# A change to a kernel

A Trainium2 kernel in raw Bass. Each change is traced through the code before it is run; then its result is given, and at the end why.

## The inputs

From the reference program:

~~~python
D_MODEL = 1024
BATCH = 1
SEQ = 2048
DEPTH = 1
D_LRU = D_MODEL // 2
D_CM = D_MODEL - D_LRU
D_MIX = D_LRU + D_CM
LRU_HEADS = 8
LRU_HEAD_DIM = D_LRU // LRU_HEADS
CM_GROUPS = 8
CONV_SHORT = 4
CONV_LONG = 31
LRU_C = 8.0
D_FF = ((8 * D_MODEL + 3 * 256 - 1) // (3 * 256)) * 256
D_IN = 2 * D_LRU + 2 * D_CM
EPS = 1e-6
kernel_name = "hymba_style_rglru_conformer_hybrid"
_drawn_inputs = setup_inputs
def setup_inputs(seed: int = 0) -> dict:
    key = jax.random.key(seed)
    ks = jax.random.split(key, 24)
    f32 = jnp.float32
    def nrm(k, shape, fan_in, scale=1.0):
        return jax.random.normal(k, shape, f32) * (scale * fan_in ** -0.5)
    def gain(k, shape):
        return 1.0 + 0.05 * jax.random.normal(k, shape, f32)
    def bias(k, shape):
        return 0.02 * jax.random.normal(k, shape, f32)
    u = jax.random.uniform(ks[9], (DEPTH, D_LRU), f32, 0.9, 0.999)
    a0 = u ** (1.0 / LRU_C)
    lru_lambda = jnp.log(a0) - jnp.log1p(-a0)
    return {
        "x": jax.random.normal(ks[0], (BATCH, SEQ, D_MODEL), f32),
        "norm_mix": gain(ks[1], (DEPTH, D_MODEL)),
        "w_in": nrm(ks[2], (DEPTH, D_MODEL, D_IN), D_MODEL),
        "conv4_w": nrm(ks[3], (DEPTH, CONV_SHORT, D_LRU), CONV_SHORT),
        "conv4_b": bias(ks[4], (DEPTH, D_LRU)),
        "gate_a_w": nrm(ks[5], (DEPTH, LRU_HEADS, LRU_HEAD_DIM, LRU_HEAD_DIM), LRU_HEAD_DIM),
        "gate_a_b": bias(ks[6], (DEPTH, D_LRU)),
        "gate_x_w": nrm(ks[7], (DEPTH, LRU_HEADS, LRU_HEAD_DIM, LRU_HEAD_DIM), LRU_HEAD_DIM),
        "gate_x_b": bias(ks[8], (DEPTH, D_LRU)),
        "lru_lambda": lru_lambda,
        "dw31_w": nrm(ks[10], (DEPTH, CONV_LONG, D_CM), CONV_LONG),
        "dw31_b": bias(ks[11], (DEPTH, D_CM)),
        "cm_ln_g": gain(ks[12], (DEPTH, D_CM)),
        "cm_ln_b": bias(ks[13], (DEPTH, D_CM)),
        "out_norm_lru": gain(ks[14], (DEPTH, D_LRU)),
        "out_norm_cm": gain(ks[15], (DEPTH, D_CM)),
        "w_out": nrm(ks[16], (DEPTH, D_MIX, D_MODEL), D_MIX, 0.5),
        "norm_ffn": gain(ks[17], (DEPTH, D_MODEL)),
        "w_gate": nrm(ks[18], (DEPTH, D_MODEL, D_FF), D_MODEL),
        "w_up": nrm(ks[19], (DEPTH, D_MODEL, D_FF), D_MODEL),
        "w_down": nrm(ks[20], (DEPTH, D_FF, D_MODEL), D_FF, 0.5),
        "norm_final": gain(ks[21], (D_MODEL,)),
    }
def setup_inputs(seed=0):
    import zlib
    import numpy as np
    out = dict(_drawn_inputs(seed))
    spreads = {}
    factors = {'gate_a_b': 8.0,
     'gate_x_b': 8.0,
     'dw31_b': 4.316,
     'cm_ln_g': 2.988,
     'cm_ln_b': 8.0,
     'out_norm_lru': 4.092,
     'out_norm_cm': 3.473,
     'norm_ffn': 3.088}
    for name, (base, spread) in spreads.items():
        noise = np.random.default_rng([zlib.crc32(name.encode()), seed]).standard_normal(out[name].shape)
        drawn = base * np.exp(spread * noise) if base else spread * noise
        out[name] = __import__('jax').numpy.asarray(drawn.astype(out[name].dtype))
    for name, factor in factors.items():
        out[name] = (out[name] * factor).astype(out[name].dtype)
    return out
~~~

## The kernel

This version passes the check below. Parts that the changes do not touch are left out, as marked.

~~~python
from contextlib import ExitStack
import concourse.bass as bass
from concourse import mybir
ALU = mybir.AluOpType
ACT = mybir.ActivationFunctionType
F32 = mybir.dt.float32
F32R = mybir.dt.float32r
BF16 = mybir.dt.bfloat16
P = 128
TILE = 512
KIB = 1024
EPS = 1e-6
LRU_C = 8.0
SCRATCH = 1024
def hybrid_block(nc, x, norm_mix, w_in, conv4_w, conv4_b, gate_a_w, gate_a_b, gate_x_w, gate_x_b,
                 lru_lambda, dw31_w, dw31_b, cm_ln_g, cm_ln_b, out_norm_lru, out_norm_cm,
                 w_out, norm_ffn, w_gate, w_up, w_down, norm_final, out):
    S, D = x.shape[1], x.shape[2]
    CH = conv4_b.shape[1]
    NJ = CH // P
    KD = D // P
    F = w_gate.shape[2]
    TAPS4, TAPS31 = conv4_w.shape[1], dw31_w.shape[1]
    HALF = 2 * TILE
    NH = S // HALF
    NS = HALF // TILE
    NT = S // P
    TPH = HALF // P
    UNITS = NH * NJ
    PPAIRS = 2 * UNITS
    FI = F // P // 2
    WOQ = KD // 2
    HD = gate_a_w.shape[2]
# ... lines 34 to 42 left out
    R_DW, R_DWB = 0, TAPS31
    R_C4 = R_DWB + 1
    R_C4B = R_C4 + TAPS4
    R_BA, R_BX, R_LAM, R_LNG, R_LNB, R_ONL, R_ONC = range(R_C4B + 1, R_C4B + 8)
    NR = R_ONC + 1
    d_scr = nc.dram_tensor("d_scr", [NJ, P, S], F32).ap()
    y_scr = nc.dram_tensor("y_scr", [NJ, P, S], F32).ap()
    hhi_scr = nc.dram_tensor("hhi_scr", [P, KD, HALF], F32).ap()
    hlo_scr = nc.dram_tensor("hlo_scr", [P, KD, HALF], F32).ap()
    x2_scr = nc.dram_tensor("x2_scr", [TPH, P, D], F32).ap()
    with ExitStack() as ctx:
        base = (nc.sbuf_base + 63) // 64 * 64
        def at(name, shape, dt, offset):
            return nc.alloc_sbuf_tensor_at(name, shape, dt, offset=base + offset)
        def sem(name):
            return ctx.enter_context(nc.semaphore(name))
        h_hi = at("h_hi", [P, KD, HALF], F32R, 0)
        h_lo = at("h_lo", [P, KD, HALF], F32R, 32 * KIB)
        wo_hi = at("wo_hi", [P, KD, D], F32R, 0)
# ... lines 62 to 68 left out
        w_hi = [at(f"w_hi{s}", [P, 2, KD, P], F32R, (64 + 16 * s) * KIB) for s in range(2)]
        w_lo = [at(f"w_lo{s}", [P, 2, KD, P], F32R, (72 + 16 * s) * KIB) for s in range(2)]
# ... lines 71 to 79 left out
        w_raw = [at(f"w_raw{s}", [P, 2, KD, P], F32, (128 + 8 * s) * KIB) for s in range(2)]
# ... lines 81 to 106 left out
        def small(name, n, dt=F32):
            nonlocal o
            t = at(name, [P, n], dt, o)
            o += (4 * n + 31) // 32 * 32
            return t
# ... lines 112 to 127 left out
        def col(j, r):
            return par[:, j * NR + r:j * NR + r + 1]
        ps = [ctx.enter_context(nc.psum_tensor(f"ps{b}", [P, TILE], F32)) for b in range(4)]
        acc = ctx.enter_context(nc.psum_tensor("acc", [P, HALF], F32))
        ps += [acc[:, 0:TILE], acc[:, TILE:HALF]]
        ps += [ctx.enter_context(nc.psum_tensor(f"ps{b}", [P, TILE], F32)) for b in (6, 7)]
        ps = [b[:, :] for b in ps]
        f32 = lambda ap: ap.bitcast(F32)
        s_par = sem("par_loaded")
        s_gw = sem("gate_weights_loaded")
        s_gmix = sem("g_row_loaded")
        s_gfin = sem("gfin_loaded")
        s_init = sem("pool_constants")
        s_part = sem("par_transposed")
        s_parc = sem("par_copied")
        s_rate = sem("rate_ready")
        s_dve = sem("dve_step")
        s_act = sem("act_step")
        s_gws = sem("gate_weights_split")
        s_x = [sem(f"x_loaded{s}") for s in range(3)]
        s_std = sem("std_ready")
        s_xn = sem("x_normed")
        s_hhi = sem("h_hi_ready")
        s_hlo = sem("h_lo_ready")
        s_aux_done = [sem(f"aux_done{b}") for b in range(2)]
        s_rr = sem("r_ready")
        s_w = [sem(f"w_loaded{s}") for s in range(2)]
        s_whi = sem("w_hi_ready")
        s_wlo = sem("w_lo_ready")
        s_pair = [sem(f"pair_done{b}") for b in range(4)]
        s_free = [sem(f"pair_free{b}") for b in range(4)]
        s_tap0 = sem("tap0_done")
        s_prod = sem("short_products_ready")
        s_cadd = sem("short_taps_added")
        s_two = sem("two_minus_p_ready")
        s_conv4 = sem("conv4_done")
        s_chi = sem("c_hi_ready")
        s_clo = sem("c_lo_ready")
        s_glu = sem("glu_done")
        s_conv31 = sem("conv31_done")
        s_te = sem("tanh_and_exp_ready")
        s_p = sem("one_minus_a_ready")
        s_q = sem("a2_minus_one_ready")
        s_root = sem("root_ready")
        s_a = sem("a_ready")
        s_ir = sem("i_ready")
        s_ic = sem("ic_done")
        s_sic = sem("sqrt_times_ic")
        s_h = sem("scan_done")
        s_hl = sem("last_state_kept")
        s_fin = sem("unit_final")
        s_dst = [sem(f"d_stored{s}") for s in range(2)]
        s_yst = [sem(f"y_stored{s}") for s in range(2)]
        s_nld = [sem(f"norm_loaded{m}") for m in range(S // TILE)]
        s_fold = sem("chunks_summed")
        s_mean = sem("mean_done")
# ... lines 184 to 199 left out
        s_ylo = sem("y_lo_ready")
        s_out = [sem(f"out_bank_done{b}") for b in range(4)]
        s_outf = [sem(f"out_bank_read{b}") for b in range(4)]
        s_xr = [sem(f"residual_loaded{n}") for n in range(4)]
        s_tr = [sem(f"turned{b}") for b in range(2)]
        s_std2 = sem("std2_ready")
        s_hn = sem("hn_ready")
        s_h2hi = sem("h2_hi_ready")
        s_h2lo = sem("h2_lo_ready")
        s_h2st = [sem(f"h2_stored{n}") for n in range(2)]
        s_x2st = [sem(f"x2_stored{n}") for n in range(2)]
        s_wd = sem("w_down_loaded")
        s_wdhi = sem("wd_hi_ready")
        s_wdlo = sem("wd_lo_ready")
        s_fhi = sem("f_hi_ready")
        s_flo = sem("f_lo_ready")
        s_h2ld = [sem(f"h2_reloaded{st}") for st in range(NS)]
        s_x2ld = sem("x2_reloaded")
        s_fstd = sem("final_std")
        s_o = sem("out_row_ready")
        s_ost = [sem(f"out_stored{n}") for n in range(2)]
        HALVES = (1, 0)
        N0 = NJ + 1
        SCAN_AT, CENTRE_AT, LATE_AT = 22, 16, 27
        W_OUT_AT = (12, 14, 17, 19)
        CENTRE_AT_LAST, ROW0_AT = 16, 24
        X_NORM_AT = (7, 8, 9, 10, 12, 13, 14, 15)
        X_LO_AT = (9, 10, 11, 12, 14, 15, 16, 17)
        SCAN_AT_LAST = 11
        NORM_STEP = {2: 2, 3: 5}
        TURN_FIRST = {(1, 0, 0): 0, (1, 0, 4): 1, (1, 1, 0): 2, (1, 1, 4): 3}
        TURN_REST = {(0, 0, 1): 4, (0, 0, 5): 5, (0, 1, 1): 6, (0, 1, 5): 7}
        GATES_REST = (0, 0, 5)
        NORM_BETWEEN = (0, 1, 2)
        TURN_LAST = {(0, 0, 0): NT - 2, (0, 0, 7): NT - 1}
        def aux_x(g):
            return g if g < TPH else g + NS * (NJ - 1)
        def aux_g(u, st):
            return (TPH if u < NJ - 1 else NT) + NS * u + st
        FOLDS = [(0, "mean"), (0, "lru"), (0, "var"), (1, "var"), (1, "cm")]
        FOLDS += [(2, "mean"), (2, "var"), (2, "lru"), (3, "mean"), (2, "cm"), (3, "var"), (3, "lru"), (3, "cm")]
        def folded(m, what):
            return 2 * (FOLDS.index((m, what)) + 1)
        def yb(w):
            return w % 2 + 2 * (w // TPH)
        AUX_USES = NT + NS * UNITS
        def turned(w):
            if w < TPH:
                return t_hi[w % 2], t_lo[w % 2], slice(0, P)
            return h2_hi, h2_lo, slice((w - TPH) * P, (w - TPH + 1) * P)
        def w_out_gain(k):
            return col(k % NJ, R_ONL if k < NJ else R_ONC)
        block = ctx.enter_context(nc.Block())
        @block.sync
        def _(sp_):
            def load_pair_from(q, a, b):
                sp_.dma_start(w_raw[q % 2][:, 0], a).then_inc(s_w[q % 2], 16)
                sp_.dma_start(w_raw[q % 2][:, 1], b).then_inc(s_w[q % 2], 16)
            def load_pair(q):
                u, which = divmod(q, 2)
                j = u % NJ
                if q >= 2:
                    sp_.wait_ge(s_wlo, q - 1)
                c0 = 2 * CH * (1 - which) + j * P
                load_pair_from(q, w_in_r[:, :, c0:c0 + P], w_in_r[:, :, c0 + CH:c0 + CH + P])
            def load_x(g):
                if g >= 3:
                    sp_.wait_ge(s_aux_done[1], aux_x(g - 3) + 1)
                sp_.dma_start(xt[g % 3][:, :], xr[g]).then_inc(s_x[g % 3], 16)
            def store_d(u):
                h, j = divmod(u, NJ)
                sp_.wait_ge(s_conv31, u + 1)
                sp_.dma_start(d_scr[j, :, h * HALF:(h + 1) * HALF], dst[u % 2][:, :]).then_inc(s_dst[u % 2], 16)
            def store_y(u):
                h, j = divmod(u, NJ)
                sp_.wait_ge(s_fin, u + 1)
                sp_.dma_start(y_scr[j, :, h * HALF:(h + 1) * HALF], gel[u % 2][:, :]).then_inc(s_yst[u % 2], 16)
# ... lines 277 to 295 left out
            def load_norm(m):
                cols = slice(m * TILE, (m + 1) * TILE)
                sp_.dma_start(nd[m][:, :, :], d_scr[:, :, cols].rearrange("j p s -> p j s")).then_inc(s_nld[m], 16)
                sp_.dma_start(ny[m][:, :, :], y_scr[:, :, cols].rearrange("j p s -> p j s")).then_inc(s_nld[m], 16)
            def store_swish(m):
                cols = slice(m * TILE, (m + 1) * TILE)
                sp_.wait_ge(s_ysw, NJ * (m + 1))
                sp_.dma_start(d_scr[:, :, cols].rearrange("j p s -> p j s"), nd[m][:, :, :]).then_inc(s_yswst[m], 16)
            def units_stored(n):
                for s in range(2):
                    sp_.wait_ge(s_dst[s], 16 * n // 2)
                    sp_.wait_ge(s_yst[s], 16 * n // 2)
            def load_w_out(n):
                q = PPAIRS + n
                sp_.wait_ge(s_wlo, q - 1)
                for e in range(2):
                    sp_.dma_start(w_raw[q % 2][:, e].rearrange("p k c -> p (k c)"),
                                  w_out_r[:, 2 * n + e]).then_inc(s_w[q % 2], 16)
            def load_raw(q):
                if q < PPAIRS:
                    load_pair(q)
                elif q < PPAIRS + WOQ:
                    load_w_out(q - PPAIRS)
            def load_y(w):
                if w >= 2:
                    sp_.wait_ge(s_ylo, w - 1)
                cols = slice(w * P, (w + 1) * P)
                sp_.dma_start(y_raw[yb(w)][:, 0:NJ], y_scr[:, :, cols].rearrange("j p s -> p j s")).then_inc(s_yl[w % 2], 16)
                sp_.dma_start(y_raw[yb(w)][:, NJ:KD], d_scr[:, :, cols].rearrange("j p s -> p j s")).then_inc(s_yl[w % 2], 16)
            def load_residual(w):
                i = w % TPH
                if w >= 4:
                    sp_.wait_ge(s_outf[0], w - 3)
                if w >= TPH:
                    sp_.wait_ge(s_x2st[i % 2], 16 * (i // 2 + 1))
                sp_.dma_start(x2[:, i], xr[w]).then_inc(s_xr[w % 4], 16)
            def store_h2(w):
                cols = slice(w * P, (w + 1) * P)
                sp_.wait_ge(s_hn, w + 1)
                sp_.dma_start(x2_scr[w], x2[:, w]).then_inc(s_x2st[w % 2], 16)
                sp_.wait_ge(s_h2lo, 2 * (w + 1))
                sp_.dma_start(hhi_scr[:, :, cols], f32(t_hi[w % 2][:, :, :])).then_inc(s_h2st[w % 2], 16)
                sp_.dma_start(hlo_scr[:, :, cols], f32(t_lo[w % 2][:, :, :])).then_inc(s_h2st[w % 2], 16)
            load_raw(2)
            load_raw(3)
            for u in range(UNITS):
# ... lines 342 to 346 left out
                elif u == UNITS - 1:
                    sp_.wait_ge(s_pair[3], PPAIRS)
                    load_norm(1)
                    store_swish(0)
# ... lines 351 to 401 left out
            def load_ffn(q, b, f0):
                load_pair_from(q, w_gate_r[:, :, f0], w_up_r[:, :, f0])
# ... lines 404 to 452 left out
            def split_lo(q):
                pool.wait_ge(s_whi, q + 1)
                g.tensor_tensor(w_lo[q % 2][:, :, :, :], w_raw[q % 2][:, :, :, :], f32(w_hi[q % 2][:, :, :, :]),
                                ALU.subtract).then_inc(s_wlo, 1)
            def output(u):
                pool.wait_ge(s_h, u + 1)
                g.tensor_tensor(gel[u % 2][:, :], gel[u % 2][:, :], cv[u % 2][:, :], ALU.mult).then_inc(s_fin, 1)
# ... lines 460 to 476 left out
            def gated_input(u):
                pool.wait_ge(s_ir, NS * (u + 1))
                pool.wait_ge(s_clo, u + 1)
                g.tensor_tensor(cv[u % 2][:, :], cv[u % 2][:, :], ib[:, :], ALU.mult).then_inc(s_ic, 1)
            def decay(u):
                pool.wait_ge(s_te, 2 * (u + 1))
                g.tensor_tensor(uw[:, :], uw[:, :], su[:, :], ALU.mult).then_inc(s_p, 1)
            def decay_square(u):
                pool.wait_ge(s_two, u + 1)
                g.tensor_tensor(su[:, :], su[:, :], uw[:, :], ALU.mult).then_inc(s_q, 1)
            def short_sums(u):
                c = cv[u % 2]
                pool.wait_ge(s_tap0, u + 1)
                pool.wait_ge(s_prod, 3 * u + 1)
                g.tensor_tensor(c[:, :], c[:, :], prod[0][:, :], ALU.add).then_inc(s_cadd, 1)
                pool.wait_ge(s_cadd, 2 * u + 1)
                pool.wait_ge(s_prod, 3 * u + 2)
                g.tensor_tensor(c[:, :], c[:, :], prod[1][:, :], ALU.add).then_inc(s_cadd, 1)
                pool.wait_ge(s_cadd, 2 * u + 2)
                pool.wait_ge(s_prod, 3 * u + 3)
                g.tensor_tensor(c[:, :], c[:, :], prod[0][:, :], ALU.add).then_inc(s_conv4, 1)
            def scan_input(u):
                pool.wait_ge(s_root, u + 1)
                pool.wait_ge(s_ic, u + 1)
                g.tensor_tensor(su[:, :], su[:, :], cv[u % 2][:, :], ALU.mult).then_inc(s_sic, 1)
            def fold(m, what):
                into = ny[m] if what == "lru" else nsq[m]
                source = nd[m] if what == "mean" else into
                pool.wait_ge(*{"mean": (s_nld[m], 32), "lru": (s_sqy, m + 1), "var": (s_sq, m + 1),
                               "cm": (s_sq2, m + 1)}[what])
                g.tensor_tensor(into[:, 0:2], source[:, 0:2], source[:, 2:4], ALU.add).then_inc(s_fold, 1)
                pool.wait_ge(s_fold, folded(m, what) - 1)
                g.tensor_tensor(into[:, 0], into[:, 0], into[:, 1], ALU.add).then_inc(s_fold, 1)
# ... lines 510 to 533 left out
            def y_lo_part(w):
                pool.wait_ge(s_yhi, w + 1)
                g.tensor_tensor(y_lo[yb(w)][:, :, :], y_raw[yb(w)][:, :, :], f32(y_hi[yb(w)][:, :, :]),
                                ALU.subtract).then_inc(s_ylo, 1)
# ... lines 538 to 559 left out
            def split_down(count):
                pool.wait_ge(s_wdhi, count)
                g.tensor_tensor(wd_lo[:, :, :], wd_raw[:, :, :], f32(wd_hi[:, :, :]), ALU.subtract).then_inc(s_wdlo, 1)
            def split_ffn(b, count):
                pool.wait_ge(s_whi, count)
                g.tensor_tensor(wf_lo[b][:, :, :, :], w_raw[b][:, :, :, :], f32(wf_hi[b][:, :, :, :]),
                                ALU.subtract).then_inc(s_wlo, 1)
# ... lines 567 to 574 left out
        def _(act):
            a = nc.scalar
            steps = [0]
            def step(ins):
                steps[0] += 1
                ins.then_inc(s_act, 1)
                act.wait_ge(s_act, steps[0])
            def split_hi(q):
                act.wait_ge(s_w[q % 2], 32 * (q // 2 + 1))
                if q >= 2:
                    act.wait_ge(s_pair[3], q - 1)
                a.copy(w_hi[q % 2][:, :, :, :], w_raw[q % 2][:, :, :, :]).then_inc(s_whi, 1)
            def x_std(g):
                act.wait_ge(s_x[g % 3], 16 * (g // 3 + 1))
                step(a.activation(junk[:, :], xt[g % 3][:, :], ACT.Square, accum_out=ssq[:, g:g + 1]))
                a.activation(rstd[:, g:g + 1], ssq[:, g:g + 1], ACT.Sqrt, bias=eps[:, 0:1], scale=1.0 / D).then_inc(s_std, 1)
            def x_hi(g):
                i = g % TPH
                for b in range(2):
                    act.wait_ge(s_aux_done[b], aux_x(g) + 1)
                    if g == TPH and b == 0:
                        act.wait_ge(s_pair[1], PPAIRS // NH)
                    if g == TPH + TPH // 2 and b == 0:
                        act.wait_ge(s_pair[3], PPAIRS // NH)
                    a.copy(h_hi[:, 4 * b:4 * b + 4, i * P:(i + 1) * P],
                           ps[6 + b].rearrange("p (k s) -> p k s", k=4)).then_inc(s_hhi, 1)
            def squares_lru(m):
                act.wait_ge(s_nld[m], 32)
                a.activation(ny[m][:, :, :], ny[m][:, :, :], ACT.Square).then_inc(s_sqy, 1)
            def squares_cm(m):
                act.wait_ge(s_dc, m + 1)
                a.activation(nsq[m][:, :, :], nd[m][:, :, :], ACT.Square).then_inc(s_sq, 1)
            def norm_std(m, bank):
                act.wait_ge(s_var, m + 1)
                a.activation(nrs[m][:, :], ps[bank], ACT.Sqrt, bias=eps[:, 0:1]).then_inc(s_nstd, 1)
            def norm_rms_lru(m, bank):
                act.wait_ge(s_rm2, m + 1)
                a.activation(rms[:, 8 * m:8 * m + 8:2], ps[bank][:, 0:4], ACT.Sqrt, bias=eps[:, 0:1]).then_inc(s_rsty, 1)
            def norm_rms_cm(m, bank):
                act.wait_ge(s_rm1, m + 1)
                a.activation(rms[:, 8 * m + 1:8 * m + 8:2], ps[bank][:, 0:4], ACT.Sqrt, bias=eps[:, 0:1]).then_inc(s_rsts, 1)
            def norm_swish(m):
                act.wait_ge(s_dn, m + 1)
                for j in range(NJ):
                    a.activation(nd[m][:, j], nd[m][:, j], ACT.Silu, scale=col(j, R_LNG), bias=col(j, R_LNB)
                                 ).then_inc(s_ysw, 1)
                act.wait_ge(s_ysw, NJ * (m + 1))
                a.activation(nsq[m][:, :, :], nd[m][:, :, :], ACT.Square).then_inc(s_sq2, 1)
            def evacuate(u, st, first):
                s = u % 2
                cols = slice(st * TILE, (st + 1) * TILE)
                done = 2 * u + (1 if first else 2)
                act.wait_ge(s_pair[2 * st], done)
                if first:
                    if st == 0 and u >= 2:
                        act.wait_ge(s_conv31, u - 1)
                        act.wait_ge(s_glu, (NS + 1) * (u - 1))
                    a.copy(glu[s][:, PAD31 + st * TILE:PAD31 + (st + 1) * TILE], ps[2 * st]).then_inc(s_free[2 * st], 1)
                else:
                    if st == 0 and u >= 1:
                        act.wait_ge(s_prod, (TAPS4 - 1) * u)
                    a.copy(xl[:, PAD4 + st * TILE:PAD4 + (st + 1) * TILE], ps[2 * st]).then_inc(s_free[2 * st], 1)
                    if st == NS - 1:
                        tap0(u)
                        short_product(u, 1)
                        short_product(u, 2)
                act.wait_ge(s_pair[2 * st + 1], done)
                if first:
                    if u >= 1:
                        act.wait_ge(s_glu, (NS + 1) * (u - 1) + st + 1)
                    a.activation(sg[:, cols], ps[2 * st + 1], ACT.Sigmoid).then_inc(s_free[2 * st + 1], 1)
                else:
                    if st == 0 and u >= 2:
                        act.wait_ge(s_yst[s], 16 * (u // 2))
                    a.activation(gel[s][:, cols], ps[2 * st + 1], ACT.Gelu_apprx_tanh).then_inc(s_free[2 * st + 1], 1)
            def tap0(u):
                h, j = divmod(u, NJ)
                halo = xh[:, j * PAD4:(j + 1) * PAD4]
                act.wait_ge(s_free[2], 2 * u + 2)
                if h == 0:
                    step(a.copy(halo, xl[:, HALF:HALF + PAD4]))
# ... lines 656 to 662 left out
            def short_product(u, k):
                if k == 1:
                    if u == 0:
                        act.wait_ge(s_gws, 2)
                    else:
                        act.wait_ge(s_conv4, u)
                if k == 2 and u >= 1:
                    act.wait_ge(s_aux_done[1], aux_g(u - 1, NS - 1) + 1)
                if k == 3:
                    act.wait_ge(s_cadd, 2 * u + 1)
                a.activation(prod[(k - 1) % 2][:, :], xl[:, k:k + HALF], ACT.Copy, scale=col(u % NJ, R_C4 + k)
                             ).then_inc(s_prod, 1)
            def gates(u):
                j = u % NJ
                for st in range(NS):
                    cols = slice(st * TILE, (st + 1) * TILE)
                    act.wait_ge(s_aux_done[0], aux_g(u, st) + 1)
                    if st == 0 and u >= 1:
                        act.wait_ge(s_h, u)
                    a.activation(uw[:, cols], ps[6], ACT.Sigmoid, bias=col(j, R_BA)).then_inc(s_rr, 1)
                    act.wait_ge(s_aux_done[1], aux_g(u, st) + 1)
                    if st == 0 and u >= 1:
                        act.wait_ge(s_ic, u)
                    a.activation(ib[:, cols], ps[7], ACT.Sigmoid, bias=col(j, R_BX)).then_inc(s_ir, 1)
            def gate_functions(u):
                j = u % NJ
                act.wait_ge(s_rr, NS * (u + 1))
                if u == 0:
                    act.wait_ge(s_rate, 3)
                a.activation(su[:, :], uw[:, :], ACT.Tanh, scale=rate[:, j:j + 1]).then_inc(s_te, 1)
                step(a.activation(uw[:, :], uw[:, :], ACT.Exp, scale=rate2[:, j:j + 1]))
                a.activation(uw[:, :], uw[:, :], ACT.Identity, bias=1.0).then_inc(s_te, 1)
            def two_minus(u):
                act.wait_ge(s_p, u + 1)
                a.activation(su[:, :], uw[:, :], ACT.Identity, scale=-1.0, bias=two[:, 0:1]).then_inc(s_two, 1)
            def root(u):
                act.wait_ge(s_q, u + 1)
                a.activation(su[:, :], su[:, :], ACT.Sqrt).then_inc(s_root, 1)
                a.activation(uw[:, :], uw[:, :], ACT.Identity, scale=-1.0, bias=1.0).then_inc(s_a, 1)
            def c_split(u):
                act.wait_ge(s_conv4, u + 1)
                if u >= 1:
                    act.wait_ge(s_aux_done[1], aux_g(u - 1, NS - 1) + 1)
                a.copy(c_hi[:, :], cv[u % 2][:, :]).then_inc(s_chi, 1)
            act.wait_ge(s_init, 9)
            for g in range(3):
                x_std(g)
            x_hi(0)
            split_hi(0)
            x_hi(1)
            for g in range(3, TPH):
                x_std(g)
                x_hi(g - 1)
            x_hi(TPH - 1)
            act.wait_ge(s_parc, 2)
            a.activation(sp[1][:, :], sp[0][:, :], ACT.Exp).then_inc(s_rate, 1)
            split_hi(1)
            act.wait_ge(s_gw, 16 * 4)
            a.copy(gw_hi[:, :, :, :], gw_raw[:, :, :, :]).then_inc(s_gws, 1)
            for u in range(UNITS):
                evacuate(u, 0, True)
                evacuate(u, 1, True)
                if 2 * u + 2 < PPAIRS:
                    split_hi(2 * u + 2)
                if u >= 1:
                    gates(u - 1)
                    gate_functions(u - 1)
                if u == NJ - 1:
                    for g in range(TPH, TPH + 3):
                        x_std(g)
                if u == N0 + 2:
                    norm_swish(0)
                evacuate(u, 0, False)
                if u == NJ - 1:
                    x_hi(TPH)
                    x_std(TPH + 3)
                    x_hi(TPH + 1)
                    x_std(TPH + 4)
                    x_hi(TPH + 2)
                    x_hi(TPH + 3)
                    x_std(TPH + 5)
                if u >= 1:
                    two_minus(u - 1)
                evacuate(u, 1, False)
                short_product(u, 3)
                if u == NJ - 1:
                    x_hi(TPH + 4)
                    x_std(TPH + 6)
                if u == NJ - 1:
                    x_hi(TPH + 5)
                    x_std(TPH + 7)
                    x_hi(TPH + 6)
                if u >= 1:
                    root(u - 1)
                if u == NJ - 1:
                    x_hi(TPH + 7)
                if 2 * u + 3 < PPAIRS:
                    split_hi(2 * u + 3)
                c_split(u)
                if u == N0:
                    squares_lru(0)
                    squares_cm(0)
                if u == N0 + 1:
                    norm_std(0, 7)
                    norm_rms_lru(0, 6)
                if u == N0 + 2:
                    norm_rms_cm(0, 6)
            def w_out_hi(n):
                q = PPAIRS + n
                act.wait_ge(s_w[q % 2], 32 * (q // 2 + 1))
                if n == 0:
                    act.wait_ge(s_pair[3], PPAIRS)
                for e in range(2):
                    ins = a.activation(wo_hi[:, 2 * n + e], w_raw[q % 2][:, e].rearrange("p k c -> p (k c)"),
                                       ACT.Copy, scale=w_out_gain(2 * n + e))
                ins.then_inc(s_whi, 1)
            def y_split(w):
                act.wait_ge(s_yl[w % 2], 32 * (w // 2 + 1))
                if w >= 2:
                    act.wait_ge(s_out[3], w - 1)
                a.copy(y_hi[yb(w)][:, :, :], y_raw[yb(w)][:, :, :]).then_inc(s_yhi, 1)
            w_out_hi(0)
            w_out_hi(1)
            gates(UNITS - 1)
            act.wait_ge(s_fin, UNITS - 1)
            y_split(0)
            gate_functions(UNITS - 1)
            w_out_hi(2)
            two_minus(UNITS - 1)
            w_out_hi(3)
            squares_lru(1)
            y_split(1)
            squares_cm(1)
            root(UNITS - 1)
            y_split(2)
            norm_rms_lru(1, 7)
            norm_std(1, 6)
            Q0 = PPAIRS + WOQ
            def ffn_hi(b, loaded, used):
                act.wait_ge(s_w[b], loaded)
                if used is not None:
                    act.wait_ge(s_pair[3], used)
                a.copy(wf_hi[b][:, :, :, :], w_raw[b][:, :, :, :]).then_inc(s_whi, 1)
            def down_hi(loaded, used):
                act.wait_ge(s_wd, loaded)
                if used is not None:
                    act.wait_ge(s_out[3], used)
                a.copy(wd_hi[:, :, :], wd_raw[:, :, :]).then_inc(s_wdhi, 1)
            def h2_hi(w):
                hi, _, cols = turned(w)
                if w == 0:
                    act.wait_ge(s_wlo, PPAIRS + WOQ)
                elif 2 <= w < TPH:
                    act.wait_ge(s_h2st[w % 2], 32 * (w // 2))
                elif w == TPH:
                    act.wait_ge(s_yswst[3], 16)
                for b in range(2):
                    act.wait_ge(s_tr[b], w + 1)
                    a.copy(hi[:, 4 * b:4 * b + 4, cols],
                           ps[6 + b].rearrange("p (k s) -> p k s", k=4)).then_inc(s_h2hi, 1)
# ... lines 823 to 853 left out
            def gate_and_hidden(h, i, more):
                for b in range(2):
                    pairs = PPAIRS + 2 * FI * h + b + 1
                    for st in range(NS):
                        n = 2 * b + st
                        act.wait_ge(s_pair[2 * st], pairs + 2 * i)
                        a.activation(act_gate[n][:, :], ps[2 * st], ACT.Silu).then_inc(s_free[2 * st], 1)
                        act.wait_ge(s_free[2 * st + 1], pairs + 2 * i)
                        if n % 2 == 0:
                            act.wait_ge(s_out[3], NT + 4 * FI * h + 4 * i)
# ... lines 864 to 883 left out
        def _(dve):
            v = nc.vector
            steps = [0]
            def step(ins):
                steps[0] += 1
                ins.then_inc(s_dve, 1)
                dve.wait_ge(s_dve, steps[0])
            def x_norm(g):
                dve.wait_ge(s_std, g + 1)
                step(v.reciprocal(rstd[:, g:g + 1], rstd[:, g:g + 1]))
                if g == 0:
                    dve.wait_ge(s_gmix, 16)
                v.scalar_tensor_tensor(out=xt[g % 3][:, :], in0=xt[g % 3][:, :], scalar=rstd[:, g:g + 1],
                                       in1=g_row[:, :], op0=ALU.mult, op1=ALU.mult).then_inc(s_xn, 1)
            def x_lo(g):
                i = g % TPH
                for b in range(2):
                    dve.wait_ge(s_hhi, 2 * g + b + 1)
                    cols = slice(i * P, (i + 1) * P)
                    v.tensor_tensor(h_lo[:, 4 * b:4 * b + 4, cols], ps[6 + b].rearrange("p (k s) -> p k s", k=4),
                                    f32(h_hi[:, 4 * b:4 * b + 4, cols]), ALU.subtract).then_inc(s_hlo, 1)
            def parameters():
                dve.wait_ge(s_part, 1)
                v.tensor_copy(par[:, :], ps[3][:, 0:NJ * NR]).then_inc(s_parc, 1)
                dve.wait_ge(s_parc, 1)
                lam = par[:, R_LAM:NJ * NR:NR]
                step(v.tensor_scalar(sp[1][:, :], lam, -1.0, None, ALU.mult))
                v.tensor_tensor(sp[0][:, :], lam, sp[1][:, :], ALU.min).then_inc(s_parc, 1)
# ... lines 912 to 930 left out
            def gate_weights_lo():
                dve.wait_ge(s_gws, 1)
                v.tensor_tensor(gw_lo[:, :, :, :], gw_raw[:, :, :, :], f32(gw_hi[:, :, :, :]), ALU.subtract
                                ).then_inc(s_gws, 1)
# ... lines 935 to 945 left out
            def norm_centre(m, bank):
                dve.wait_ge(s_mean, m + 1)
                v.tensor_tensor(nd[m][:, :, :], nd[m][:, :, :], ps[bank][:, None, :].broadcast_to([P, NJ, TILE]),
                                ALU.subtract).then_inc(s_dc, 1)
            def norm_scale(m):
                dve.wait_ge(s_nstd, m + 1)
                step(v.reciprocal(nrs[m][:, :], nrs[m][:, :]))
                dve.wait_ge(s_sq, m + 1)
                v.tensor_tensor(nd[m][:, :, :], nd[m][:, :, :], nrs[m][:, None, :].broadcast_to([P, NJ, TILE]),
                                ALU.mult).then_inc(s_dn, 1)
            def norm_rms(m):
                dve.wait_ge(s_rsty, m + 1)
                dve.wait_ge(s_rsts, m + 1)
                v.reciprocal(rms[:, 8 * m:8 * m + 8], rms[:, 8 * m:8 * m + 8]).then_inc(s_rms, 1)
            def scan(u):
                h, j = divmod(u, NJ)
                s = u % 2
                dve.wait_ge(s_sic, u + 1)
                dve.wait_ge(s_a, u + 1)
                if u == NJ:
                    dve.wait_ge(s_hl, NJ)
                v.tensor_tensor_scan(cv[s][:, :], uw[:, :], su[:, :], 0.0 if h == 0 else hl[:, j:j + 1],
                                     ALU.mult, ALU.add).then_inc(s_h, 1)
                if h == 0:
                    dve.wait_ge(s_h, u + 1)
                    v.tensor_copy(hl[:, j:j + 1], cv[s][:, HALF - 1:HALF]).then_inc(s_hl, 1)
            def w_out_lo(n):
                q = PPAIRS + n
                dve.wait_ge(s_whi, q + 1)
                for e in range(2):
                    k = 2 * n + e
                    ins = v.scalar_tensor_tensor(out=wo_lo[:, k], in0=w_raw[q % 2][:, e].rearrange("p k c -> p (k c)"),
                                                 scalar=w_out_gain(k), in1=f32(wo_hi[:, k]),
                                                 op0=ALU.mult, op1=ALU.subtract)
                ins.then_inc(s_wlo, 1)
# ... lines 981 to 1044 left out
            def h2_lo(w):
                i = w % TPH
                hi, lo, cols = turned(w)
                for b in range(2):
                    dve.wait_ge(s_h2hi, 2 * w + b + 1)
                    v.tensor_tensor(lo[:, 4 * b:4 * b + 4, cols], ps[6 + b].rearrange("p (k s) -> p k s", k=4),
                                    f32(hi[:, 4 * b:4 * b + 4, cols]), ALU.subtract).then_inc(s_h2lo, 1)
# ... lines 1052 to 1090 left out
            def down_sum(h, i, e):
                t, dh = divmod(e, 2)
                bank, use = e % 4, e // 4
                if e == 0:
                    for q in range(4):
                        dve.wait_ge(s_outf[q], NT + 4 * FI * h + 4 * i)
                    if h:
                        dve.wait_ge(s_x2ld, 16 * TPH)
                dve.wait_ge(s_out[bank], NT + 4 * FI * h + use + 1 + 4 * i)
                v.tensor_tensor(x2[:, t, dh * TILE:(dh + 1) * TILE], x2[:, t, dh * TILE:(dh + 1) * TILE],
                                ps[4 + bank], ALU.add).then_inc(s_outf[bank], 1)
            def final_row(h, t):
                n = h * TPH + t
                if n == 0:
                    dve.wait_ge(s_gfin, 16)
                dve.wait_ge(s_fstd, n + 1)
                step(v.reciprocal(rstd[:, t:t + 1], rstd[:, t:t + 1]))
                if n >= 2:
                    dve.wait_ge(s_ost[n % 2], 16 * (n // 2))
                v.scalar_tensor_tensor(out=hn[n % 2][:, :], in0=x2[:, t], scalar=rstd[:, t:t + 1], in1=gfin[:, :],
                                       op0=ALU.mult, op1=ALU.mult).then_inc(s_o, 1)
# ... lines 1112 to 1122 left out
        def _(pe):
            def product(bank, lhs, rhs, chunks, start=True, stop=True, before=None):
                for n, c in enumerate(chunks):
                    if before:
                        before(c)
                    first, last = start and n == 0, stop and n == len(chunks) - 1
                    pe.matmul(bank, lhs[0](c), rhs[0](c), start=first, stop=False)
                    pe.matmul(bank, lhs[0](c), rhs[1](c), start=False, stop=False)
                    mm = pe.matmul(bank, lhs[1](c), rhs[0](c), start=False, stop=last)
                return mm
            def pair(whi, wlo, hhi, hlo, used, tile_ready=None, turn=None):
                for st in range(NS):
                    cols = slice(st * TILE, (st + 1) * TILE)
                    if tile_ready:
                        tile_ready(st)
                    for e in range(2):
                        if used is not None:
                            pe.wait_ge(s_free[2 * st + e], used)
                        product(ps[2 * st + e],
                                (lambda k: whi[:, e, k], lambda k: wlo[:, e, k]),
                                (lambda k: hhi[:, k, cols], lambda k: hlo[:, k, cols]),
                                range(KD), before=turn and (lambda k: turn(st, e, k))).then_inc(s_pair[2 * st + e], 1)
            def turn_x(g):
                pe.wait_ge(s_xn, g + 1)
                for b in range(2):
                    free_aux(b, aux_x(g))
                    for k in range(4):
                        c = (4 * b + k) * P
                        mm = pe.transpose(ps[6 + b][:, k * P:(k + 1) * P], xt[g % 3][:, c:c + P], ident[:, :])
                    mm.then_inc(s_aux_done[b], 1)
            def free_aux(b, use):
                turned = sum(aux_x(g) < use for g in range(NT))
                gates = sum(aux_g(u, st) < use for u in range(UNITS) for st in range(NS))
                if turned:
                    pe.wait_ge(s_hlo, 2 * (turned - 1) + b + 1)
                if gates:
                    pe.wait_ge(s_rr if b == 0 else s_ir, gates)
            def summed(m, what):
                if (m, what) in FOLDS:
                    pe.wait_ge(s_fold, folded(m, what))
                    return (ny if what == "lru" else nsq)[m], 1
                tile, ready = {"mean": (nd[m], s_nld[m]), "lru": (ny[m], s_sqy),
                               "var": (nsq[m], s_sq), "cm": (nsq[m], s_sq2)}[what]
                pe.wait_ge(ready, 32 if what == "mean" else m + 1)
                return tile, NJ
            def norm_rows(m, what, bank, done):
                tile, chunks = summed(m, what)
                for j in range(chunks):
                    mm = pe.matmul(ps[bank], mean_w[:, :], tile[:, j], start=j == 0, stop=j == chunks - 1)
                mm.then_inc(done, 1)
            def norm_columns(m, what, bank, done):
                tile, chunks = summed(m, what)
                for t in range(TILE // P):
                    for j in range(chunks):
                        mm = pe.matmul(ps[bank][:, t:t + 1], tile[:, j, t * P:(t + 1) * P], mean_w[:, 0:1],
                                       start=j == 0, stop=j == chunks - 1)
                mm.then_inc(done, 1)
            def norm_mean(m, bank):
                norm_rows(m, "mean", bank, s_mean)
            def norm_var(m, bank):
                norm_rows(m, "var", bank, s_var)
            def norm_sums_lru(m, bank):
                norm_columns(m, "lru", bank, s_rm2)
            def norm_sums_cm(m, bank):
                norm_columns(m, "cm", bank, s_rm1)
# ... lines 1188 to 1190 left out
            for j in range(NJ):
                mm = pe.transpose(ps[3][:, j * NR:(j + 1) * NR], par_rows[0:NR, j * P:(j + 1) * P], ident[0:NR, 0:NR])
            mm.then_inc(s_part, 1)
            for g in range(1, TPH // 2):
                turn_x(g)
            def project(q):
                h, r = divmod(q, 2 * NJ)
                pe.wait_ge(s_wlo, q + 1)
                def tiles(st):
                    pe.wait_ge(s_hlo, 2 * (h * TPH + (st + 1) * TILE // P))
                    if q == 0 and st == 1:
                        pe.wait_ge(s_parc, 1)
                def turn(st, e, k):
                    if q % 2 == 1 and q > 1 and (st, e, k) == GATES_REST:
                        gates_tile(q // 2 - 1, 1)
                    if q in (2 * N0 + 2, 2 * N0 + 4) and (st, e, k) == NORM_BETWEEN:
                        pe.wait_ge(s_rr, NS * (q // 2 - 1))
                        pe.wait_ge(s_ir, NS * (q // 2 - 1))
                        if q == 2 * N0 + 2:
                            norm_mean(0, 6)
                        else:
                            norm_var(0, 7)
                            norm_sums_lru(0, 6)
                    if r == 0 and (st, e, k) in TURN_REST:
                        turn_x(h * TPH + TURN_REST[st, e, k])
                    if r == 2 * NJ - 1 and h + 1 < NH and (st, e, k) in TURN_FIRST:
                        turn_x((h + 1) * TPH + TURN_FIRST[st, e, k])
                pair(w_hi[q % 2], w_lo[q % 2], h_hi, h_lo, q if q else None, tiles if r == 0 else None, turn)
            def gates_ready(u):
                pe.wait_ge(s_clo, u + 1)
                if u == 0:
                    pe.wait_ge(s_gws, 2)
                if u == N0:
                    pe.wait_ge(s_dc, 1)
                if u == N0 + 1:
                    pe.wait_ge(s_rsty, 1)
                    pe.wait_ge(s_nstd, 1)
                if u == N0 + 2:
                    pe.wait_ge(s_rsts, 1)
            def gates_tile(u, st):
                j = u % NJ
                cols = slice(st * TILE, (st + 1) * TILE)
                for e in range(2):
                    free_aux(e, aux_g(u, st))
                    product(ps[6 + e], (lambda c: gw_hi[:, j, e], lambda c: gw_lo[:, j, e]),
                            (lambda c: c_hi[:, cols], lambda c: c_lo[:, cols]), range(1)
                            ).then_inc(s_aux_done[e], 1)
            for u in range(UNITS):
                project(2 * u)
                if u >= 1:
                    gates_ready(u - 1)
                    gates_tile(u - 1, 0)
                project(2 * u + 1)
            pe.wait_ge(s_rr, NS * (UNITS - 1))
            norm_sums_cm(0, 6)
            gates_ready(UNITS - 1)
            for st in range(NS):
                gates_tile(UNITS - 1, st)
            def turn_h2(w):
                pe.wait_ge(s_hn, w + 1)
                for b in range(2):
                    if w:
                        pe.wait_ge(s_h2lo, 2 * (w - 1) + b + 1)
                    else:
                        pe.wait_ge(s_nstd if b == 0 else s_rsty, 2)
                    for k in range(4):
                        c = (4 * b + k) * P
                        mm = pe.transpose(ps[6 + b][:, k * P:(k + 1) * P], hn[w % 2][:, c:c + P], ident[:, :])
                    mm.then_inc(s_tr[b], 1)
            free_aux(0, AUX_USES)
            norm_mean(1, 6)
            for b in range(4):
                pe.wait_ge(s_free[b], PPAIRS)
            def norm_steps(w):
                if w == NORM_STEP[2] + 1:
                    pe.wait_ge(s_conv31, UNITS)
                    norm_sums_cm(1, 5)
                for m, first in NORM_STEP.items():
                    if w - first == 1:
                        pe.wait_ge(*((s_conv31, UNITS) if m == 2 else (s_dc, 3)))
                        norm_mean(m, 4)
                    if w - first == 2:
# ... lines 1273 to 1280 left out
            for w in range(NT):
                b = yb(w)
                pe.wait_ge(s_ylo, w + 1)
                for group in range(2):
                    if group:
                        norm_steps(w)
                    if w == 0:
                        pe.wait_ge(s_wlo, PPAIRS + WOQ // 2 * (group + 1))
                    for dh in range(2):
                        e = 2 * group + dh
# ... lines 1291 to 1305 left out
            def last_rows(st, e, k):
                if (st, e, k) in TURN_LAST:
                    turn_h2(TURN_LAST[st, e, k])
            def last_tiles(st):
                pe.wait_ge(s_h2lo, 2 * (TPH + (st + 1) * TILE // P))
                for e in range(2):
                    pe.wait_ge(s_outf[2 * st + e], NT)
            def iteration(h, i, first=False):
# ... lines 1314 to 1320 left out
                for t0 in range(0, TPH, 2):
                    for c in range(2):
                        if c == 0 and t0 == 0:
                            pe.wait_ge(s_flo, 4 * FI * h + 2 + 4 * i)
                        if c == 1 and t0 in (0, TPH // 2):
                            pe.wait_ge(s_flo, 4 * FI * h + (3 if t0 == 0 else 4) + 4 * i)
                        for e in range(4):
                            t, dh = t0 + e // 2, e % 2
# ... lines 1329 to 1334 left out
                            if c == 1:
                                mm.then_inc(s_out[e], 1)
            pe.wait_ge(s_rsty, 4)
            pe.wait_ge(s_rsts, 4)
# ... lines 1339 to 1345 left out
_INS = ["x", "norm_mix", "w_in", "conv4_w", "conv4_b", "gate_a_w", "gate_a_b", "gate_x_w", "gate_x_b",
        "lru_lambda", "dw31_w", "dw31_b", "cm_ln_g", "cm_ln_b", "out_norm_lru", "out_norm_cm", "w_out",
        "norm_ffn", "w_gate", "w_up", "w_down", "norm_final"]
def kernel(**inputs):
# ... lines 1350 to 1354 left out
    for name in _INS:
        a = np.ascontiguousarray(inputs[name])
        arrays[f"in_{name}"] = a
        args.append(nc.dram_tensor(f"in_{name}", a.shape, mybir.dt.from_np(a.dtype), kind="ExternalInput").ap())
    shape = inputs["x"].shape
    args.append(nc.dram_tensor("out_block", shape, F32, kind="ExternalOutput").ap())
# ... lines 1361 to 1364 left out
~~~

## The check

Each version is built for the chip and then run in the instruction-level simulator with its race detector on. The run must end, and the outputs must be finite and agree with the reference within bounds. A version can fail by a data race, a semaphore race, a deadlock, NaN or inf, wrong values, a read of memory that it has not written, or a refusal by the build. The simulator fills memory that was never written with NaN and refuses most reads of bytes that still belong to an earlier tile.

## Change 1, to the kernel above

~~~diff
--- before.py
+++ after.py
@@ -156,6 +156,7 @@
         s_wlo = sem("w_lo_ready")
         s_pair = [sem(f"pair_done{b}") for b in range(4)]
         s_free = [sem(f"pair_free{b}") for b in range(4)]
+        s_krow = sem("h_row_last_used")
         s_tap0 = sem("tap0_done")
         s_prod = sem("short_products_ready")
         s_cadd = sem("short_taps_added")
@@ -704,6 +705,17 @@
                 if u >= 1:
                     act.wait_ge(s_aux_done[1], aux_g(u - 1, NS - 1) + 1)
                 a.copy(c_hi[:, :], cv[u % 2][:, :]).then_inc(s_chi, 1)
+            def w_out_hi(n):
+                q = PPAIRS + n
+                act.wait_ge(s_w[q % 2], 32 * (q // 2 + 1))
+                if n < WOQ - 1:
+                    act.wait_ge(s_krow, n + 1)
+                else:
+                    act.wait_ge(s_pair[3], PPAIRS)
+                for e in range(2):
+                    ins = a.activation(wo_hi[:, 2 * n + e], w_raw[q % 2][:, e].rearrange("p k c -> p (k c)"),
+                                       ACT.Copy, scale=w_out_gain(2 * n + e))
+                ins.then_inc(s_whi, 1)
             act.wait_ge(s_init, 9)
             for g in range(3):
                 x_std(g)
@@ -732,6 +744,12 @@
                         x_std(g)
                 if u == N0 + 2:
                     norm_swish(0)
+                if u == UNITS - 1:
+                    two_minus(u - 1)
+                    w_out_hi(0)
+                    w_out_hi(1)
+                    w_out_hi(2)
+                    root(u - 1)
                 evacuate(u, 0, False)
                 if u == NJ - 1:
                     x_hi(TPH)
@@ -741,7 +759,7 @@
                     x_hi(TPH + 2)
                     x_hi(TPH + 3)
                     x_std(TPH + 5)
-                if u >= 1:
+                if 1 <= u < UNITS - 1:
                     two_minus(u - 1)
                 evacuate(u, 1, False)
                 short_product(u, 3)
@@ -752,7 +770,7 @@
                     x_hi(TPH + 5)
                     x_std(TPH + 7)
                     x_hi(TPH + 6)
-                if u >= 1:
+                if 1 <= u < UNITS - 1:
                     root(u - 1)
                 if u == NJ - 1:
                     x_hi(TPH + 7)
@@ -767,29 +785,17 @@
                     norm_rms_lru(0, 6)
                 if u == N0 + 2:
                     norm_rms_cm(0, 6)
-            def w_out_hi(n):
-                q = PPAIRS + n
-                act.wait_ge(s_w[q % 2], 32 * (q // 2 + 1))
-                if n == 0:
-                    act.wait_ge(s_pair[3], PPAIRS)
-                for e in range(2):
-                    ins = a.activation(wo_hi[:, 2 * n + e], w_raw[q % 2][:, e].rearrange("p k c -> p (k c)"),
-                                       ACT.Copy, scale=w_out_gain(2 * n + e))
-                ins.then_inc(s_whi, 1)
             def y_split(w):
                 act.wait_ge(s_yl[w % 2], 32 * (w // 2 + 1))
                 if w >= 2:
                     act.wait_ge(s_out[3], w - 1)
                 a.copy(y_hi[yb(w)][:, :, :], y_raw[yb(w)][:, :, :]).then_inc(s_yhi, 1)
-            w_out_hi(0)
-            w_out_hi(1)
+            w_out_hi(3)
             gates(UNITS - 1)
             act.wait_ge(s_fin, UNITS - 1)
             y_split(0)
             gate_functions(UNITS - 1)
-            w_out_hi(2)
             two_minus(UNITS - 1)
-            w_out_hi(3)
             squares_lru(1)
             y_split(1)
             squares_cm(1)
@@ -1215,7 +1221,28 @@
                         turn_x(h * TPH + TURN_REST[st, e, k])
                     if r == 2 * NJ - 1 and h + 1 < NH and (st, e, k) in TURN_FIRST:
                         turn_x((h + 1) * TPH + TURN_FIRST[st, e, k])
-                pair(w_hi[q % 2], w_lo[q % 2], h_hi, h_lo, q if q else None, tiles if r == 0 else None, turn)
+                if q == PPAIRS - 1:
+                    last_pair(q)
+                else:
+                    pair(w_hi[q % 2], w_lo[q % 2], h_hi, h_lo, q if q else None, tiles if r == 0 else None, turn)
+            def last_pair(q):
+                whi, wlo = w_hi[q % 2], w_lo[q % 2]
+                for b in range(4):
+                    pe.wait_ge(s_free[b], q)
+                for k in range(KD):
+                    for st in range(NS):
+                        cols = slice(st * TILE, (st + 1) * TILE)
+                        for e in range(2):
+                            if (st, e, k) == (1, 1, 0):
+                                gates_tile(q // 2 - 1, 1)
+                            mm = product(ps[2 * st + e],
+                                         (lambda k: whi[:, e, k], lambda k: wlo[:, e, k]),
+                                         (lambda k: h_hi[:, k, cols], lambda k: h_lo[:, k, cols]),
+                                         [k], start=k == 0, stop=k == KD - 1)
+                            if k == KD - 1:
+                                mm.then_inc(s_pair[2 * st + e], 1)
+                    if k < KD - 1 and k % 2 == 1:
+                        mm.then_inc(s_krow, 1)
             def gates_ready(u):
                 pe.wait_ge(s_clo, u + 1)
                 if u == 0:
~~~

### Trace

1. The diff, in order.
 - Hunk 1 adds semaphore `s_krow`.
 - Hunk 2 defines `w_out_hi` earlier on ACT. It writes `wo_hi[:, 2n+e]`, reads `w_raw[q % 2]`, and for n < 3 waits on `s_krow`.
 - Hunk 3 puts `two_minus(6)`, `w_out_hi(0)`, `(1)`, `(2)`, `root(6)` before `evacuate(7, 0, False)`.
 - Hunks 4 and 5 drop the old `two_minus` and `root` places for u = 7.
 - Hunk 6 removes the old definition and calls and leaves `w_out_hi(3)` before `gates(7)`.
 - Hunk 7 sends q = 15 to `last_pair`: k outermost, banks 0-3, `gates_tile(6, 1)` on banks 6 and 7, and increments of `s_krow`.

2. Constants: S = 2048, HALF = 1024, NH = 2, NJ = 4, UNITS = 8, PPAIRS = 16, KD = 8, WOQ = 4, N0 = 5, NT = 16. `w_out_hi(0..3)` use q = 16..19 and `w_raw` slots 0, 1, 0, 1.

3. Do the new matmul groups disturb each other? For k = 0 each of banks 0, 1, 2, 3 gets its first matmul with `start=True`. For k = 1..7, `start=k == 0` is False. The four groups lie in four different banks, and the Trainium skill's PSUM page says a first matmul clears the written bits of its own bank only. `gates_tile` uses banks 6 and 7. Each bank gets 24 matmuls, and `stop` falls on the last one at k = 7. The lambdas are called inside `product` at once, so e, k and `cols` are current. The sums are intact.

4. Does PE start safely? It waits `s_free[b] >= 15` for b = 0..3. The fifteenth increments come from `evacuate(7, 0, True)` and `evacuate(7, 1, True)`, which precede `gates(6)` on ACT. At (1, 1, 0), `gates_tile(6, 1)` has use number `aux_g(6, 1)` = 16 + 12 + 1 = 29, so `free_aux` asks for 13 of `s_rr` or `s_ir`; `gates(6)` at st = 0 supplies the thirteenth. `gates(6)` at st = 1 then gets its aux banks. No cycle here. `turn` had nothing else for q = 15: TURN_FIRST needs h + 1 < 2, and NORM_BETWEEN applies to q = 12 and 14.

5. Does `wo_hi` overwrite `h_hi` too early? Both start at offset 0 with 4 KiB rows, so `wo_hi` rows 2n, 2n+1 cover `h_hi` rows 2n, 2n+1. `s_krow` rises after k = 1, 3, 5, giving 1, 2, 3. The increment sits on the last matmul of that k, for st = 1, e = 1. The skill's TensorE page has matmuls complete in program order, so all reads of rows up to 2n+1 are finished when `s_krow` reaches n+1. n = 3 waits for `s_pair[3] >= 16`. The overlap is ordered. `w_out_lo(n)` waits `s_whi >= 17+n`, which carries the same order to its writes.

6. Are the reads of `w_raw` matched to loads? n = 0 waits `s_w[0] >= 288`, n = 1 waits `s_w[1] >= 288`, n = 2 waits `s_w[0] >= 320`. The producer is `load_w_out(n)`, which first does `sp_.wait_ge(s_wlo, q - 1)`: 15 for q = 16, 16 for q = 17, 17 for q = 18, 18 for q = 19.

7. Who supplies those values? `split_lo(14)` makes `s_wlo` 15 and `split_lo(15)` makes it 16. Their high halves come from `split_hi(14)` and `split_hi(15)` in trips u = 6 of ACT. The seventeenth increment can only come from `w_out_lo(0)` on DVE, the reader of slot 0. So `w_out_hi(2)` on ACT now waits for DVE to finish `w_out_lo(0)`.

8. Does DVE reach `w_out_lo(0)` while ACT stands in `w_out_hi(2)`? Its place is in conv31, which is left out. The printed constants are `W_OUT_AT = (12, 14, 17, 19)` and `SCAN_AT_LAST = 11`, beside `SCAN_AT, CENTRE_AT, LATE_AT = 22, 16, 27`. They read as positions among the 31 taps, the last-unit form replacing 22 by 11. With these, a scan is issued at position 11 of unit 7's convolution and `w_out_lo(0)` at position 12.

9. Which scan is at position 11? It cannot be `scan(7)` ahead of those parts: before the change `root(7)` followed `w_out_hi(3)`, whose load needs `s_wlo >= 18`, that is `w_out_lo(1)` at position 14. That would have hung the passing kernel. `scan(6)` fits: before the change `root(6)` preceded `w_out_hi(0)`, and `gates(7)` wants `s_h >= 7` before `w_out_hi(2)`.

10. Follow the wait of `scan(6)`: `dve.wait_ge(s_sic, 7)` and `dve.wait_ge(s_a, 7)`. Both depend on `root(6)`: `s_a` is incremented there, and `scan_input(6)` on Pool waits `s_root >= 7`. The new ACT order is `two_minus(6)`, `w_out_hi(0)`, `w_out_hi(1)`, `w_out_hi(2)`, `root(6)`. The circle is:
 - ACT in `w_out_hi(2)` waits `s_w[0] >= 320`.
 - Sync in `load_w_out(2)` waits `s_wlo >= 17`.
 - DVE must pass `scan(6)` before `w_out_lo(0)`.
 - `scan(6)` waits for `s_a` and `s_sic` at 7, which need `root(6)`, queued behind `w_out_hi(2)`.
 No value in this circle depends on timing.

11. Could `w_out_hi(0)` and `(1)` stall by themselves? They need only `s_wlo` 15 and 16 and `s_krow` 1 and 2, and PE does not wait for the later evacuations of unit 7 inside `last_pair`. These two are reachable. `two_minus(6)` needs `s_p >= 7`, from `decay(6)` after `s_te >= 14`, which `gate_functions(6)` has already given. `decay_square(6)` may then run, but `root(6)` is not reached.

12. Other removed neighbours: `evacuate(7, 0, False)` and `tap0(7)` move after the block. PE needs them only as `s_free[b] >= 16` after `last_pair`. `w_out_hi(3)` would wait on `w_out_lo(1)` and `s_pair[3] >= 16`, which is ordered if the circle did not exist. The table `uw` stays unwritten between `two_minus(6)` and `root(6)`, so the values would hold.

13. Weighing: the accumulation, the row overlap and the semaphore counts close. The circle through `w_out_hi(2)`, `load_w_out(2)`, `w_out_lo(0)`, `scan(6)` and `root(6)` does not. Its one unprinted link is the order inside conv31, which the constants 11 and 12 and step 9 support. The forecast is that ACT, DVE, sync and Pool stop in unit 7 and the run never ends.

Verdict before the run: it deadlocks (chance of passing: 10 in 100).

### Result

The version deadlocked.

~~~text
DeadlockException: Deadlock detected!
simulate(): machine quiescent with 5 timeline(s) still parked — deadlock:
  Core 0: SP waits for PL, PL waits for ACT, ACT waits for SP.
  The program has branches, so an instruction said to be still to come may never run.
  Core 0: SP is stuck at I-297 (DMACopy, kernel.py:277): unit_final (Sem153) is 6 and must be >= 7. PL I-890 (TensorTensor, kernel.py:460) would add 1, but comes 9 instructions after I-876, where PL is stuck; 1 more instruction would add to it.
  Core 0: PL is stuck at I-876 (EventSemaphore, just before kernel.py:492): tap0_done (Sem134) is 7 and must be >= 8. ACT I-1621 (Activation, kernel.py:662) would add 1, but comes 14 instructions after I-1602, where ACT is stuck.
  Core 0: ACT is stuck at I-1602 (EventSemaphore, just before kernel.py:716): w_loaded0 (Sem121) is 288 and must be >= 320. SP I-299 (DMACopy, kernel.py:313) would add 16, but comes 1 instruction after I-297, where SP is stuck; 9 more instructions would add to it.
  Core 0: PE is stuck at I-5599 (EventSemaphore, just before kernel.py:1135): c_lo_ready (Sem140) is 7 and must be >= 8. PL I-888 (TensorTensor, kernel.py:528) would add 1, but comes 8 instructions after I-876, where PL is stuck.
  Core 0: DVE is stuck at I-2816 (EventSemaphore, just before kernel.py:973): sqrt_times_ic (Sem150) is 6 and must be >= 7. PL I-886 (TensorTensor, kernel.py:502) would add 1, but comes 7 instructions after I-876, where PL is stuck; 1 more instruction would add to it.
~~~

## Trying a fix

ACT stands in `w_out_hi(2)`: `w_loaded0` is 288 and must be 320. SP would supply it through `load_w_out(2)`, but stands before that in `store_y(6)`, wanting `unit_final` 7. Pool's `output(6)` comes nine instructions after `short_sums(7)`, where Pool wants `tap0_done` 8. ACT gives that in `evacuate(7, 1, False)`, behind the added `w_out_hi(2)`. Step 10 named ACT's wait, but this return path runs through `tap0(7)`, so moving `root(6)` first would not suffice. Pool also puts `scan_input(6)`, DVE's missing `sqrt_times_ic`, after `short_sums(7)`, and the `c_lo_ready` add, likely fed by `c_split(7)`, before `output(6)`. So `w_out_hi(2)` must follow `c_split(7)`. `w_out_hi(3)` must follow it, since `w_out_lo` counts `s_whi` in order. Their earlier places supply both orders.

~~~diff
--- before.py
+++ after.py
@@ -749,5 +749,4 @@
                     w_out_hi(0)
                     w_out_hi(1)
-                    w_out_hi(2)
                     root(u - 1)
                 evacuate(u, 0, False)
@@ -791,10 +790,11 @@
                     act.wait_ge(s_out[3], w - 1)
                 a.copy(y_hi[yb(w)][:, :, :], y_raw[yb(w)][:, :, :]).then_inc(s_yhi, 1)
-            w_out_hi(3)
             gates(UNITS - 1)
             act.wait_ge(s_fin, UNITS - 1)
             y_split(0)
             gate_functions(UNITS - 1)
+            w_out_hi(2)
             two_minus(UNITS - 1)
+            w_out_hi(3)
             squares_lru(1)
             y_split(1)
~~~

ACT now reaches `tap0(7)` and `c_split(7)` after two conversions whose loads need only `s_wlo` 15 and 16, so Pool, DVE and SP can go on. The last two conversions wait where the passing kernel waited. `last_pair`, `s_krow` and the early `w_out_hi(0)` and `w_out_hi(1)` remain. The risk is a hidden race of early `wo_hi` or `wo_lo` writes with a left-out overlap, or `decay_square(6)` standing later on Pool than the message suggests. Chance of passing: 85 in 100.

The patched version passed the check.

The run confirms that the circle is gone and that no second fault shows in the simulator; the patched version was not run on a chip. The patch cures the fault by order alone. It gives up the early `w_out_hi(2)` and `w_out_hi(3)`; the wait on `s_krow` for 3 is now met in advance by `evacuate(7, 1, False)`. Following `c_split(7)` rests on left-out lines, and no run tested `w_out_hi(3)`'s move alone.

## Why change 1 failed

The deciding rule comes from the code: each queue is in order, and a wait cannot be met by an increment queued behind it, on its own engine or through others. The passing kernel was protected because `w_out_hi(2)` came after the loop, and so after `tap0(7)`. A chip should hang too (not run): the Trainium skill's page on debugging hangs names an unsatisfiable set of semaphore waits as a cause.

The trace in hindsight. The verdict was right: `w_out_hi(2)` was put ahead of work its own load depends on. Steps 8 to 10 reached it through a circle other than the one reported.
Step 10, "Sync in `load_w_out(2)` waits `s_wlo >= 17`": SP was parked earlier, in `store_y(6)`.
Step 12, "PE needs them only as `s_free[b] >= 16`": PE parked on `s_clo`, which also needs `tap0(7)`. The step also did not ask who else needs `tap0(7)`: Pool does, in `short_sums(7)`, and that wait closes the reported circle.
The one unprinted link in step 13 belongs to the circle forecast there; the reported circle runs through the SP and Pool queue orders, which are left out of the print and which only the messages show.
The stop of `scan(6)` and the reach of `w_out_hi(2)` are settled; that `w_out_lo(0)` comes after the scan rested on left-out lines and is only likely. The trace named no second fault, and the run of the patched version showed none.

To carry over. When a wait on a load is moved earlier on one engine, list the load's own waits and everything queued before it on its issuing queue, and check that none of it needs, directly or through other engines, work the waiting engine now does later, here `tap0(7)` through `short_sums(7)` and `store_y(6)`.
